# Layer stack of FFN, mLSTM, window attention, HGRN and compressed attention blocks

A Trainium2 kernel in raw Bass, and a series of changes to it. Each change is traced through the code, then its result is given.

The kernel walks PLAN step by step and records instructions into one queue per engine: PE, DVE, ACT, Pool and a load queue. A recorded instruction can yield a token, a pair of semaphore name and count, and a later instruction that is handed this token waits for the count. Activations stay in SBUF as `xr` plus the split pair `xh` and `xl`, eight chunks of 128 rows by 512 tokens, and matmul results go through eight PSUM banks. Both attention loops are software pipelines over 32 units: first computes scores, second the exponentials, scale the normalisation on Pool, third the transposes and fourth the product with the values. Each `Buf` keeps in `free` the tokens of its last users, and the next writer waits on them.

## The inputs

The reference program's inputs, by name, type and shape:

~~~text
x: float32 [1, 512, 1024]
ffn_w_in: float32 [2, 2, 1024, 5632]
ffn_w_out: float32 [2, 2, 2816, 1024]
ln_g: float32 [2, 3, 1024]
ln_b: float32 [2, 3, 1024]
ml_w_in: float32 [1, 1024, 3088]
ml_gate_b: float32 [1, 16]
ml_norm_g: float32 [1, 1024]
ml_w_out: float32 [1, 1024, 1024]
at_w_in: float32 [1, 1024, 1536]
at_sink: float32 [1, 16]
at_w_out: float32 [1, 1024, 1024]
w_in_2: float32 [2, 1024, 3352]
w_out_2: float32 [2, 1024, 1024]
hg_lb_logits_2: float32 [2, 512]
hg_gnorm_2: float32 [2, 128]
q_gain_2: float32 [2, 64]
k_gain_2: float32 [2, 3, 64]
cmp_pe_k_2: float32 [2, 32, 64]
cmp_w1_k_2: float32 [2, 2048, 256]
cmp_w2_k_2: float32 [2, 256, 64]
cmp_pe_v_2: float32 [2, 32, 64]
cmp_w1_v_2: float32 [2, 2048, 256]
cmp_w2_v_2: float32 [2, 256, 64]
w_ffn_in_2: float32 [2, 1024, 5632]
w_ffn_out_2: float32 [2, 2816, 1024]
norm_mix_2: float32 [2, 1024]
norm_ffn_2: float32 [2, 1024]
~~~

## The kernel

This version passes the check below. Parts that the changes do not touch are left out, as marked.

~~~python
from contextlib import ExitStack
import numpy as np
import concourse.bass as bass
from concourse import mybir
P = 128
T = 512
D = 1024
KD = D // P
FF = 2816
KF = FF // P
ALPHA = 4 ** 0.25
LN_EPS = 1e-5
RMS_EPS = 1e-6
NEG = -1e30
UT = 8
NRAW = 5
NW = 4
NLD = 4
AHEAD = 2
ALU = mybir.AluOpType
ACT = mybir.ActivationFunctionType
AX = mybir.AxisListType.X
# ... lines 23 to 25 left out
V_LNG, V_LNB = 0, 48
V_EPS = 96
V_GB = 100
V_MNG = 104
V_SINK = 112
V_LB = 128
V_HGN = 144
V_QG, V_KG = 146, 148
V_NM, V_NF = 156, 172
V_N = 192
# ... lines 36 to 74 left out
def table_spans():
    at, spans = 0, {}
    for k, v in lay_tables().items():
        spans[k] = (at, v.shape[1])
        at += v.shape[1]
    return spans, at
SPANS, TABLE_N = table_spans()
MARKS = []
class Queue:
    def __init__(self, sem):
        self.sem = sem
        self.n = 0
        self.items = []
        self.seen = {}
    def wait(self, waits):
        for w in waits:
            if w is None:
                continue
            if isinstance(w, (list, tuple)) and not (len(w) == 2 and isinstance(w[0], str)):
                self.wait(w)
                continue
            sem, value = w
            if self.seen.get(sem, 0) < value:
                self.seen[sem] = value
                self.items.append(("wait", sem, value))
    def put(self, fn, waits, signal=True):
        self.wait(waits)
# ... lines 102 to 115 left out
class Vec(Queue):
    def tt(self, out, a, b, op, *w):
        return self.put(lambda e: e.tensor_tensor(out, a, b, op), w)
    def ts(self, out, a, s1, op0, *w, s2=None, op1=None):
        if op1 is None:
            return self.put(lambda e: e.tensor_scalar(out, a, s1, None, op0), w)
        return self.put(lambda e: e.tensor_scalar(out, a, s1, s2, op0, op1), w)
    def stt(self, out, a, s, b, op0, op1, *w):
        return self.put(lambda e: e.scalar_tensor_tensor(out=out, in0=a, scalar=s, in1=b, op0=op0, op1=op1), w)
    def copy(self, out, a, *w):
        return self.put(lambda e: e.tensor_copy(out, a), w)
    def recip(self, out, a, *w):
        return self.put(lambda e: e.reciprocal(out, a), w)
    def scan(self, out, a, b, op0, op1, *w):
        return self.put(lambda e: e.tensor_tensor_scan(out, a, b, 0.0, op0, op1), w)
    def maxneg(self, out, a, *w):
        return self.put(lambda e: e.tensor_reduce(out, a, AX, ALU.max, negate=True), w)
    def pick(self, out, mask, a, *w):
        return self.put(lambda e: e.copy_predicated(out, mask, a), w)
    def fill(self, out, v, *w):
        return self.put(lambda e: e.memset(out, v), w)
class Act(Queue):
    def act(self, out, a, func, *w, scale=1.0, bias=0.0, total=None):
        if total is None:
            return self.put(lambda e: e.activation(out, a, func, bias=bias, scale=scale), w)
        return self.put(lambda e: e.activation(out, a, func, bias=bias, scale=scale, accum_out=total), w)
    def copy(self, out, a, *w):
        return self.put(lambda e: e.activation(out, a, ACT.Copy), w)
class Pe(Queue):
    def mm(self, out, l, r, start, stop, *w, signal=False):
        return self.put(lambda e: e.matmul(out, l, r, start=start, stop=stop), w, signal)
    def turn(self, out, a, ident, *w, signal=False):
        return self.put(lambda e: e.transpose(out, a, ident), w, signal)
class Buf:
    def __init__(self, ap):
        self.ap = ap
        self.free = []
def f32(ap):
    return ap.bitcast(F32)
# ... lines 155 to 164 left out
def run_all(g):
    for _ in g:
        pass
def build(nc, xin, wst, vec, tab, mats_in, out, plan):
    with ExitStack() as ctx:
        def sem(name):
            return ctx.enter_context(nc.semaphore(name))
        def sb(name, shape, dt=F32, scope=ctx):
            return scope.enter_context(nc.sbuf_tensor(name, shape, dt))
# ... lines 174 to 180 left out
        ps = ctx.enter_context(nc.psum_tensor("ps", [P, 8, 512], F32))
# ... lines 182 to 191 left out
        ident, mean1024 = res[:, 0:P], res[:, P:2 * P]
        def table(tile, first, last=None):
            a = SPANS[first][0]
            z = sum(SPANS[last or first])
            return load(tile, tab[:, a:z])
        loads = [0]
        def load(dst, src, *w):
            i, n = loads[0] % NLD, loads[0] // NLD
            loads[0] += 1
            sp.wait([w, (f"ld{i}", 16 * n) if n else None])
            sp.items.append(("dma", lambda e: e.dma_start(dst, src), f"ld{i}"))
            return (f"ld{i}", 16 * (n + 1))
# ... lines 204 to 220 left out
        def fetch(u):
            while fetched[0] <= u and fetched[0] < n_units:
                landed[fetched[0]] = prep(fetched[0])
                fetched[0] += 1
# ... lines 225 to 235 left out
        tile_n = [0]
        def gemm(kt, hi, lo, out, waits, *w, first=True, last=True, n=None):
            tok = None
            for k in range(kt):
# ... lines 240 to 245 left out
                wh, wl = whi[s][:, j * P:(j + 1) * P], wlo[s][:, j * P:(j + 1) * P]
                a = first and k == 0
                b = last and k == kt - 1
                pe.mm(out, wh, hi(k), a, False, need, waits(k), *(w if k == 0 else ()))
# ... lines 250 to 276 left out
        def spawn(g, now=False):
            if now:
                next(g, None)
            pending.append(g)
        def tick():
            for g in list(pending):
                if next(g, "end") == "end":
                    pending.remove(g)
        def drain():
            while pending:
                tick()
        def take(free):
            while not free:
                yield
            return free.pop(0)
        st = {"xr": [None] * KD, "x": [[] for _ in range(KD)], "xused": None, "ticks": (3,)}
        rot = [0]
        def next_bank(k=4):
            b = bank[rot[0] % k]
            rot[0] += 1
            return b
        def xk(k):
            return st["x"][k]
        def project(b):
            t = gemm(KD, lambda k: xh[:, k, :], lambda k: xl[:, k, :], b.ap, xk, b.free)
            st["xused"] = t
            tick()
            return t
# ... lines 305 to 319 left out
        def prescale():
            for k in range(KD):
                st["xr"][k] = pool.ts(xr[:, k, :], xr[:, k, :], ALPHA, ALU.mult, st["xr"][k], s2=1.0, op1=ALU.mult)
        class Norm:
            def __init__(self, square):
                self.square = square
                self.acc = tmp[4]
                self.tok = None
            def add(self, k, t):
                z = xr[:, k, :]
                if self.square:
                    if k == 0:
                        self.tok = act.act(self.acc.ap, z, ACT.Square, t, self.acc.free)
                    else:
                        s = tmp[k % 2]
                        a = act.act(s.ap, z, ACT.Square, t, s.free)
                        self.tok = pool.tt(self.acc.ap, self.acc.ap, s.ap, ALU.add, a, self.tok)
                        s.free = [self.tok]
                elif k == 0:
                    self.tok = pool.put(lambda e: e.tensor_copy(self.acc.ap, z), [t, self.acc.free])
                else:
                    self.tok = pool.tt(self.acc.ap, self.acc.ap, z, ALU.add, t, self.tok)
        def layer_norm(nm, l, scale_next):
            b = next_bank()
# ... lines 344 to 361 left out
            for k in range(KD):
                g, o = vc[:, V_LNG + 8 * l + k:V_LNG + 8 * l + k + 1], vc[:, V_LNB + 8 * l + k:V_LNB + 8 * l + k + 1]
                n = dve.tt(xr[:, k, :], xr[:, k, :], rc.ap, ALU.mult, r)
                a = act.act(xh[:, k, :], xr[:, k, :], ACT.Identity, n, st["xused"], scale=g, bias=o)
                y = dve.ts(xr[:, k, :], xr[:, k, :], g, ALU.mult, a, n, s2=o, op1=ALU.add)
                d = dve.tt(xl[:, k, :], xr[:, k, :], f32(xh[:, k, :]), ALU.subtract, y, st["xused"])
# ... lines 368 to 372 left out
        def rms_norm(nm, col):
# ... lines 374 to 381 left out
            for k in range(KD):
                g = vc[:, col + k:col + k + 1]
                s = tmp[k % 2]
                n = dve.tt(s.ap, xr[:, k, :], rc.ap, ALU.mult, r, st["xr"][k], s.free)
                a = act.act(xh[:, k, :], s.ap, ACT.Copy, n, st["xused"], scale=g)
                d = dve.stt(xl[:, k, :], s.ap, g, f32(xh[:, k, :]), ALU.mult, ALU.subtract, a, n, st["xused"])
                s.free = [d]
                st["x"][k] = [a, d]
            rc.free = [d]
        def residual(k, b, t, by, nm):
            d = dve.stt(xr[:, k, :], b.ap, by, xr[:, k, :], ALU.mult, ALU.add, t, st["xr"][k])
            b.free = [d]
            st["xr"][k] = d
            if nm is not None:
                nm.add(k, d)
# ... lines 397 to 429 left out
        def to_tokens(dst, src, b, *w):
            for i in range(4):
                t = pe.turn(b.ap[:, i * P:(i + 1) * P], src[:, i * P:(i + 1) * P], ident, *(list(w) + b.free if i == 0 else []), signal=(i == 3))
            c = dve.copy(dst, b.ap.rearrange("p (i f) -> p i f", i=4), t)
            b.free = [c]
            return t, c
        def mark(name):
            MARKS.append((name, sum(x[0] == "do" for x in pe.items)))
        def fence(last=None):
            if last is None:
                last = [(q.sem, q.n) for q in (pe, act, dve, pool) if q.n]
            for q in (pe, act, dve, pool, sp):
                q.wait(list(last))
        def col(c, n=1, rows=slice(0, P)):
            return vc[rows, c:c + n]
        def over(ap, n):
            return ap[:, None, :].broadcast_to([ap.shape[0], n, ap.shape[1]])
        def along(ap, n):
            return ap[:, :, None].broadcast_to([ap.shape[0], ap.shape[1], n])
        def zeros(places):
            for x in places:
                t = pool.fill(x, 0.0, (pool.sem, pool.n))
            return t
        def store_parts(k, src, *w):
            a = act.copy(xh[:, k, :], src, *w)
            d = dve.tt(xl[:, k, :], src, f32(xh[:, k, :]), ALU.subtract, a, *w)
            st["x"][k] = [a, d]
            return d
        def mlstm():
            fence(mem_free)
            scope = ExitStack()
            def bufs(name, n, shape):
                return [Buf(sb(f"m{name}{i}", shape, F32, scope)) for i in range(n)]
            qb, kb, vb = bufs("q", 2, [P, T]), bufs("k", 2, [P, T]), bufs("v", 2, [P, 4, 2 * P])
            og = sb("mo", [P, 8, T], F32, scope)
            hs = sb("mh", [P, 8, T], F32, scope)
            tb = sb("mtb", [P, 4 * P], F32, scope)
            le, ge, one, mean256 = (tb[:, i * P:(i + 1) * P] for i in range(4))
            ct = table(tb[:, :], "mle", "mean256")
            rows = [sb(f"mr{i}", [64, T], F32, scope) for i in range(3)]
            nM, nm, fx = (r[:, :] for r in rows)
# ... lines 471 to 476 left out
            def gates(b, t):
# ... lines 478 to 485 left out
                a = act.act(e1[0:64, :], f[0:64, :], ACT.Abs, d)
                a = act.act(e2[0:64, :], e1[0:64, :], ACT.Exp, a, scale=-1.0)
                d = dve.ts(e2[0:64, :], e2[0:64, :], 1.0, ALU.add, a)
                a = act.act(e1[0:64, :], e2[0:64, :], ACT.Ln, d)
                d = dve.stt(f[0:64, :], f[0:64, :], 0.0, e1[0:64, :], ALU.min, ALU.subtract, a)
                d1 = dve.fill(e2[0:64, :], 1.0)
                yield
                dve.scan(e1[0:32, :], e2[0:32, :], f[0:32, :], ALU.mult, ALU.add, d, d1)
# ... lines 494 to 569 left out
            def finish(h, r, acc, e, a2, t):
# ... lines 571 to 577 left out
                for c in range(2):
# ... lines 579 to 583 left out
                    else:
                        s = yield from take(temps)
                        y2 = dve.tt(s.ap, acc[c].ap, s1.ap, ALU.mult, y, s.free)
                        acc[c].free = [y2]
                        g = pool.tt(o, o, s.ap, ALU.add, y2, done["h", 2 * h + c])
                        s.free = [g]
                        temps.append(s)
# ... lines 591 to 624 left out
                temps.append(s)
            def copied(b, t, dst, scale, key):
                done[key] = act.act(dst.ap[:, :], b.ap, ACT.Copy, t, dst.free, scale=scale)
                b.free = [done[key]]
            for h in range(4):
# ... lines 630 to 644 left out
                if h:
                    while ("n", 2 * h - 1) not in done and len(pending) > 6:
                        tick()
                spawn(mix(h))
            for c in range(8):
# ... lines 650 to 653 left out
                done["o", c] = a
                for x in range(c + 1):
                    if ("m", x) not in done and ("n", x) in done:
                        done["m", x] = pool.tt(hs[:, x, :], hs[:, x, :], og[:, x, :], ALU.mult, done["n", x], done["o", x])
            mark('ml drain')
            drain()
            for c in range(8):
                if ("m", c) not in done:
                    done["m", c] = dve.tt(hs[:, c, :], hs[:, c, :], og[:, c, :], ALU.mult, done["n", c], done["o", c])
                d = store_parts(c, hs[:, c, :], done["m", c], st["xused"])
            st["ticks"] = (3,)
            scope.close()
            mem_free[:] = [d, st["x"][7]]
        def window():
            fence(mem_free)
            scope = ExitStack()
            q = sb("wq", [P, 8, T], F32, scope)
            kz = sb("wk", [P, 2, 2, T], F32, scope)
            zero = zeros([kz[64 - 64 * g:128 - 64 * g, g, :, :] for g in range(2)])
            vt = sb("wv", [P, 4, 2 * P], F32, scope)
            dist = sb("wd", [P, 3 * P], F32, scope)
            ct = table(dist[:, :], "dist")
            sx = [Buf(sb(f"ws{i}", [P, 2, 3 * P], F32, scope)) for i in range(2)]
            pp = [Buf(sb(f"wp{i}", [P, 2, 3 * P], F32, scope)) for i in range(4)]
            pt = [Buf(sb(f"wt{i}", [P, 2, 3 * P], F32, scope)) for i in range(2)]
            nsink = sb("wns", [P, 16], F32, scope)
            small = [Buf(sb(f"wm{i}", [P, 16], F32, scope)) for i in range(3)]
            ns = dve.ts(nsink[:, :], col(V_SINK, 16), -1.0, ALU.mult, s2=1.0, op1=ALU.mult)
            bs = [next_bank(), next_bank()]
            ts = pair(*bs)
            for c in range(2):
                bs[c].free = [act.copy(kz[0:64, 0, c, :], bs[c].ap[0:64, :], ts[c]),
                              dve.copy(kz[64:128, 1, c, :], bs[c].ap[64:128, :], ts[c])]
            for c in range(2):
                b = next_bank()
                t = project(b)
                s = tmp[c % 2]
# ... lines 691 to 694 left out
            for c in range(8):
                b = next_bank()
                t = project(b)
                a = act.act(q[:, c, :], b.ap, ACT.Copy, t, scale=0.125)
                b.free = [a]
            pe.wait([a, d, zero])
            dve.wait([ct, ns])
            mark('win mix')
            units = [(t, i) for t in range(8) for i in range(4)]
            stage = {}
            def first(n):
                t, i = units[n]
                j0, j1 = max(0, i - 1), min(3, i + 1)
                for g in range(2):
                    b = bank[2 * (n % 2) + g]
                    x = pe.mm(b.ap[:, 0:(j1 - j0 + 1) * P], q[:, t, i * P:(i + 1) * P],
                              kz[:, g, t // 4, j0 * P:(j1 + 1) * P], True, True, b.free, signal=True)
                stage[n] = x
            def second(n):
                t, i = units[n]
                j0, j1 = max(0, i - 1), min(3, i + 1)
                w = (j1 - j0 + 1) * P
                at = (j0 - i + 1) * P
                s, p, m = sx[n % 2], pp[n % 4], small[n % 3]
                for g in range(2):
                    slope = float(np.float32(2.0 ** (-8.0 * (WIN_ORDER[2 * t + g] + 1) / 16)))
                    b = bank[2 * (n % 2) + g]
                    d = dve.stt(s.ap[:, g, 0:w], dist[:, at:at + w], -slope, b.ap[:, 0:w], ALU.mult, ALU.add, stage[n], s.free)
                    b.free = [d]
                nm, sums, es = m.ap[:, 0:2], m.ap[:, 2:4], m.ap[:, 4:6]
                d = dve.maxneg(nm, s.ap[:, :, 0:w], d, m.free)
                d = dve.tt(nm, nm, nsink[:, 2 * t:2 * t + 2], ALU.min, d)
                d2 = dve.tt(es, nm, col(V_SINK + 2 * t, 2), ALU.add, d)
                for g in range(2):
                    a = act.act(p.ap[:, g, 0:w], s.ap[:, g, 0:w], ACT.Exp, d, p.free, bias=nm[:, g:g + 1], total=sums[:, g:g + 1])
                s.free = [a]
                stage[n] = act.act(es, es, ACT.Exp, d2)
            def scale(n):
                t, i = units[n]
                w = (min(3, i + 1) - max(0, i - 1) + 1) * P
                p, m = pp[n % 4], small[n % 3]
                sums, es = m.ap[:, 2:4], m.ap[:, 4:6]
                d = dve.tt(sums, sums, es, ALU.add, stage[n])
                d = dve.recip(sums, sums, d)
                d2 = pool.ts(p.ap[:, 0, 0:w], p.ap[:, 0, 0:w], sums[:, 0:1], ALU.mult, d, s2=1.0, op1=ALU.mult)
                d3 = pool.ts(p.ap[:, 1, 0:w], p.ap[:, 1, 0:w], sums[:, 1:2], ALU.mult, d, s2=1.0, op1=ALU.mult)
                m.free = [d2, d3]
                stage[n] = [d2, d3]
            def third(n):
                t, i = units[n]
                nk = min(3, i + 1) - max(0, i - 1) + 1
                p, y = pp[n % 4], pt[n % 2]
                for g in range(2):
                    b = bank[4 + g]
                    for j in range(nk):
                        x = pe.turn(b.ap[:, j * P:(j + 1) * P], p.ap[:, g, j * P:(j + 1) * P], ident, stage[n], b.free, signal=(j == nk - 1))
                    if g:
                        z = dve.copy(y.ap[:, g, 0:nk * P], b.ap[:, 0:nk * P], x, y.free)
                    else:
                        z = act.copy(y.ap[:, g, 0:nk * P], b.ap[:, 0:nk * P], x, y.free)
                    b.free = [z]
                    stage[n, g] = z
                p.free = [x]
            def fourth(n):
                t, i = units[n]
                j0, j1 = max(0, i - 1), min(3, i + 1)
                b, y = bank[6 + t % 2], pt[n % 2]
                for g in range(2):
                    for j in range(j0, j1 + 1):
                        at = (t // 4) * P + 64 * g
                        x = pe.mm(b.ap[64 * g:64 * g + 64, i * P:(i + 1) * P], vt[:, j, at:at + 64],
                                  y.ap[:, g, (j - j0) * P:(j - j0 + 1) * P], j == j0, j == j1, stage[n, g],
                                  b.free, signal=(g == 1 and j == j1))
                y.free = [x]
                if i == 3:
                    b.free = [store_parts(t, b.ap, x, st["xused"])]
                    b.free += st["x"][t]
            first(0)
            for n in range(len(units) + 4):
                if n + 1 < len(units):
                    first(n + 1)
                if n < len(units):
                    second(n)
                if 0 <= n - 1 < len(units):
                    scale(n - 1)
                if 0 <= n - 4:
                    fourth(n - 4)
                if 0 <= n - 3 < len(units):
                    third(n - 3)
            scope.close()
            mem_free[:] = b.free
        class Hgrn:
            def __init__(self, l, hres, scope, banks, temps):
                self.l, self.hres, self.banks, self.temps = l, hres, banks, temps
                def bufs(name, n, shape):
                    return [Buf(sb(f"h{name}{l}{i}", shape, F32, scope)) for i in range(n)]
                self.q, self.k, self.b = bufs("q", 2, [P, T]), bufs("k", 2, [P, T]), bufs("b", 2, [P, T])
                self.v = bufs("v", 2, [P, 4, P])
                self.x, self.qe, self.ke = bufs("x", 3, [P, T]), bufs("qe", 2, [P, T]), bufs("ke", 2, [P, T])
                self.ad, self.ao = bufs("ad", 2, [P, T]), bufs("ao", 1, [P, 6 * P])
                tb = sb(f"htb{l}", [P, 6 * P + T], F32, scope)
                self.lbs = lbs = sb(f"hlb{l}", [P, 48], F32, scope)
                self.ct = table(tb[:, :], "lv16", "keep")
# ... lines 798 to 813 left out
                self.lb_ok = dve.ts(c[7], c[6], -1.0, ALU.mult, d, s2=1.0, op1=ALU.add)
                self.chain = [dve.fill(x.ap[:, :], 0.0) for x in self.ad]
                self.off = [None] * 4
                self.count = [0] * 4
# ... lines 818 to 854 left out
            def level(self, h, half, x):
# ... lines 856 to 859 left out
                if half:
                    d = dve.tt(v(x.ap[:, :]), v(bh.ap[:, :]), along(v(bh.ap[:, :])[:, :, half - 1], 2 * half), ALU.subtract, self.done["b", h], x.free)
                    act.act(v(x.ap[:, :])[:, :, 0:half], v(x.ap[:, :])[:, :, 0:half], ACT.Exp, d, scale=-1.0)
                    a = act.act(v(x.ap[:, :])[:, :, half:], v(x.ap[:, :])[:, :, half:], ACT.Exp)
                    yield
                    qq = yield from take(self.qe)
                    ek = yield from take(self.ke)
                    d1 = dve.tt(qq.ap[:, :], q.ap[:, :], x.ap[:, :], ALU.mult, a, self.done["q", h], qq.free)
                    d2 = pool.tt(ek.ap[:, :], k.ap[:, :], x.ap[:, :], ALU.mult, a, self.done["k", h], ek.free)
                    x.free = [d1, d2]
                    self.x.append(x)
# ... lines 871 to 902 left out
            def between(self, h, x, x2):
# ... lines 904 to 912 left out
                ek = yield from take(self.ke)
                d1 = pool.tt(ek.ap[:, 0:384], k.ap[:, 0:384], x.ap[:, 0:384], ALU.mult, a0, ek.free)
                d2 = dve.tt(qq.ap[:, 0:384], q.ap[:, P:T], x2.ap[:, 0:384], ALU.mult, a, qq.free)
                d3 = pool.ts(ek.ap[:, 384:T], ek.ap[:, 0:P], lbs[:, 33:34], ALU.mult, d1, a, s2=1.0, op1=ALU.mult)
                d4 = dve.ts(qq.ap[:, 384:T], qq.ap[:, 256:384], lbs[:, 34:35], ALU.mult, d2, s2=1.0, op1=ALU.mult)
                x.free = x2.free = [d3, d4]
# ... lines 919 to 923 left out
                K = lambda i: ek.ap[:, i * P:(i + 1) * P]
                Q = lambda i: qq.ap[:, i * P:(i + 1) * P]
# ... lines 926 to 974 left out
            b.free = [a]
            yield
            pb = yield from take(banks)
            for i in range(4):
                t = pe.turn(pb.ap[:, i * P:(i + 1) * P], s.ap[:, i * P:(i + 1) * P], ident, a, pb.free, signal=(i == 3))
            s.free = [t]
            temps.append(s)
            yield
            c = dve.copy(dst, pb.ap.rearrange("p (i f) -> p i f", i=4), t, dbuf.free)
            pb.free = [c]
            banks.append(pb)
            done[key] = c
        class Attention:
            def __init__(self, l, scope, early, banks, temps):
                self.l, self.banks, self.temps = l, banks, temps
                self.q = sb(f"nq{l}", [P, 4, T], F32, scope)
                self.kz = sb(f"nk{l}", [P, 2, 2, T], F32, scope)
                self.vt = sb(f"nv{l}", [P, 2, 4, P], F32, scope)
                tb = sb(f"ntb{l}", [P, 5 * P + 2 * T], F32, scope)
                self.mats = sb(f"nm{l}", [P, 2, 160], F32, scope)
                self.kc = sb(f"nkc{l}", [P, 2, 32], F32, scope)
                self.zero = zeros([x for g in range(2) for x in (self.kz[64 - 64 * g:128 - 64 * g, g, :, :], self.kc[64 - 64 * g:128 - 64 * g, g, :])])
                self.vcm = sb(f"nvc{l}", [32, P], F32, scope)
                self.gt = sb(f"ng{l}", [P, 4, 24], F32, scope)
                self.st1 = sb(f"ns{l}", [P, 80], F32, scope)
                self.le, self.rotm, self.mean64, self.cneg, self.cone = (tb[:, i * P:(i + 1) * P] for i in range(5))
                self.ct = [table(tb[:, :], "le", "sin"), load(self.mats[:, :, :], mats_in[l].rearrange("c p n -> p c n"))]
                self.cos, self.sin = tb[:, 5 * P:5 * P + T], tb[:, 5 * P + T:]
                self.xx = sb(f"nx{l}", [P, 16, 62], F32, early)
                self.xxh = sb(f"nxh{l}", [P, 16, 62], F32R, early)
                self.xxl = sb(f"nxl{l}", [P, 16, 62], F32R, early)
                self.hid = sb(f"nh{l}", [P, 2, 62], F32, early)
                self.cc = sb(f"nc{l}", [P, 2, T], F32, early)
                self.qg = dve.ts(self.st1[:, 0:1], col(V_QG + l), 0.125, ALU.mult, s2=1.0, op1=ALU.mult)
                self.done = {}
            def head_norm(self, dst, src, gain, c, s, n, t, b, home, key):
                s0 = yield from take(self.temps)
                s1 = yield from take(self.temps)
                a = act.act(s0.ap[:, 0:n], src, ACT.Square, t, s0.free)
                yield
                b2 = yield from take(self.banks)
                m = pe.mm(b2.ap[:, 0:n], self.mean64, s0.ap[:, 0:n], True, True, a, b2.free, self.ct, signal=True)
                yield
                a = act.act(s1.ap[:, 0:n], b2.ap[:, 0:n], ACT.Sqrt, m, s1.free, bias=col(V_EPS + 1))
                b2.free = [a]
                self.banks.append(b2)
                d = dve.recip(s1.ap[:, 0:n], s1.ap[:, 0:n], a)
                d = dve.stt(s0.ap[:, 0:n], src, gain, s1.ap[:, 0:n], ALU.mult, ALU.mult, d, m, self.qg)
                b.free = [d]
                if home is not None:
                    home.append(b)
                yield
                b3 = yield from take(self.banks)
                m = pe.mm(b3.ap[:, 0:n], self.rotm, s0.ap[:, 0:n], True, True, d, b3.free, signal=True)
                d1 = pool.tt(s0.ap[:, 0:n], s0.ap[:, 0:n], c, ALU.mult, m, self.ct)
                yield
                d2 = dve.tt(s1.ap[:, 0:n], b3.ap[:, 0:n], s, ALU.mult, m, self.ct)
                b3.free = [d2]
                self.banks.append(b3)
                if isinstance(dst, list):
                    d = [dve.tt(dst[g], s0.ap[64 * g:64 * g + 64, 0:n], s1.ap[64 * g:64 * g + 64, 0:n], ALU.add, d1, d2) for g in range(2)]
                else:
                    d = dve.tt(dst, s0.ap[:, 0:n], s1.ap[:, 0:n], ALU.add, d1, d2)
                s0.free = s1.free = [d]
                self.temps += [s0, s1]
                self.done[key] = d
            def compress(self, c):
# ... lines 1042 to 1045 left out
                for g in range(2):
                    rg = slice(64 * g, 64 * g + 64)
                    src = self.cc[rg, c, :].rearrange("p (n c) -> p c n", c=16)
                    pos = self.mats[rg, c, 0:32]
                    for par in range(2):
                        for up in range(2):
                            o = self.xx[64 * par:64 * par + 64, 8 * up:8 * up + 8, 31 * g:31 * g + 31]
                            y = dve.tt(o, src[:, par::2, up:up + 31], along(pos[:, 16 * up + par:16 * up + 16:2], 31), ALU.add, d, used, self.ct)
                    yield
                a = act.copy(self.xxh[:, :, :], self.xx[:, :, :], y, used)
                y = dve.tt(self.xxl[:, :, :], self.xx[:, :, :], f32(self.xxh[:, :, :]), ALU.subtract, a, used)
                self.done["x", c] = [a, y]
            def plain(self, c):
                b = next_bank(2)
                t = project(b)
                self.done["c", c] = act.copy(self.cc[:, c, :], b.ap, t)
                b.free = [self.done["c", c]]
            def key(self, c):
                b = next_bank(2)
                t = project(b)
                spawn(self.freed(b, [self.kz[64 * g:64 * g + 64, g, c, :] for g in range(2)], col(V_KG + 4 * self.l + 1 + c), t, ("k", c)), now=True)
            def query(self, c):
                b = next_bank(2)
                t = project(b)
                spawn(self.freed(b, self.q[:, c, :], self.st1[:, 0:1], t, ("q", c)), now=True)
            def freed(self, b, dst, gain, t, key):
                s = yield from take(self.temps)
                a = act.copy(s.ap, b.ap, t, s.free)
                b.free = [a]
                yield from self.head_norm(dst, s.ap, gain, self.cos, self.sin, T, a, s, self.temps, key)
            def value(self, c):
                b = next_bank(2)
                t = project(b)
                spawn(transposed(Buf(None), self.vt[:, c, :, :], b, t, self.banks, self.temps, self.done, ("v", c)), now=True)
            def gates(self):
                b = next_bank(2)
                t = project(b)
                spawn(self.gate_task(b, t), now=True)
# ... lines 1084 to 1097 left out
            def hidden(self, c):
# ... lines 1099 to 1102 left out
                for hh in range(2):
                    b = next_bank(2)
                    t = gemm(16, lambda k: self.xxh[:, k, :], lambda k: self.xxl[:, k, :], b.ap[:, 0:62], lambda k: w, b.free)
                    h = act.act(self.hid[:, hh, :], b.ap[:, 0:62], ACT.Silu, t, self.done.get("hid"))
                    b.free = [h]
                    tick()
                self.done["cfree", 1] = t
                spawn(self.second_layer(c, h))
            def second_layer(self, c, h):
# ... lines 1112 to 1114 left out
                for g in range(2):
                    for hh in range(2):
                        t = pe.mm(b.ap[64 * g:64 * g + 64, 0:31], w2[:, hh, :], self.hid[:, hh, 31 * g:31 * g + 31], hh == 0, hh == 1, h, b.free, self.ct, signal=True)
                self.done["hid"] = t
                if c == 0:
                    yield from self.head_norm([self.kc[64 * g:64 * g + 64, g, 0:31] for g in range(2)], b.ap[:, 0:31], col(V_KG + 4 * self.l), self.cos[:, 31::16], self.sin[:, 31::16], 31, t, b, self.banks, "kc")
                    return
                yield
# ... lines 1123 to 1135 left out
        def attend(o, scope):
            l, q, kz, vt, kc, vcm, gt, st1, le, cneg, cone = o.l, o.q, o.kz, o.vt, o.kc, o.vcm, o.gt, o.st1, o.le, o.cneg, o.cone
            pc = sb(f"npc{l}", [P, 32, 31], F32, scope)
            pct = sb(f"npt{l}", [32, 32, P], F32, scope)
# ... lines 1140 to 1145 left out
            for hf in range(2):
                b = bank[hf]
                for t in range(4):
                    for i in range(4):
                        at = 4 * t + i
                        x = pe.mm(b.ap[:, 32 * at:32 * at + 31], q[:, t, i * P:(i + 1) * P], kc[:, hf, 0:31], True, True, b.free, signal=True)
                p3 = pc[:, 16 * hf:16 * hf + 16, :]
                s3 = b.ap.rearrange("p (u n) -> p u n", n=32)[:, :, 0:31]
# ... lines 1154 to 1160 left out
                a = act.act(p3, p3, ACT.Exp, y)
                y = dve.put(lambda e, s=s, p3=p3: e.tensor_reduce(s, p3, AX, ALU.add), [a])
                y = dve.recip(s, s, y)
                for u in range(4):
                    head = 4 * hf + u
                    w = dve.tt(s[:, 4 * u:4 * u + 4], s[:, 4 * u:4 * u + 4], gt[:, :, 3 * head], ALU.mult, y, gt_ok)
                y = dve.tt(p3, p3, along(s, 31), ALU.mult, w)
                c1 = cone.rearrange("p (i n) -> p i n", n=32)[:, :, 0:31]
                for u in range(4):
                    y2 = dve.tt(p3[:, 4 * u:4 * u + 4, :], p3[:, 4 * u:4 * u + 4, :], c1, ALU.mult, y)
                for u in range(4):
                    b = bank[4 + u]
                    for i in range(4):
                        x = pe.turn(b.ap[0:31, i * P:(i + 1) * P], p3[:, 4 * u + i, :], ident, y2, b.free, signal=True)
                    z = act.copy(pct[0:31, 16 * hf + 4 * u:16 * hf + 4 * u + 4, :], b.ap[0:31, :].rearrange("p (i f) -> p i f", i=4), x)
                    b.free = [z]
            pe.wait([z, o.zero])
            mark('att')
            units = [(t, g, i) for t in range(4) for i in (0, 1, 2, 3) for g in range(2)]
            stage = {}
            def first(n):
                t, g, i = units[n]
                for br in range(2):
                    b = bank[2 * (n % 2) + br]
                    stage[n] = pe.mm(b.ap[:, 0:(i + 1) * P], q[:, t, i * P:(i + 1) * P],
                                     kz[:, g, br, 0:(i + 1) * P], True, True, b.free, signal=True)
            def second(n):
                t, g, i = units[n]
                head = t + 4 * g
                w = (i + 1) * P
                two = ps[:, 2 * (n % 2):2 * (n % 2) + 2, :]
                pair = (bank[2 * (n % 2)], bank[2 * (n % 2) + 1])
                p, m = pp[n % 4], small[n % 3]
                nm, sums = m.ap[:, 0:2], m.ap[:, 2:4]
                d = dve.tt(two[:, :, i * P:w], two[:, :, i * P:w], over(le, 2), ALU.add, stage[n])
                d = dve.maxneg(nm, two[:, :, 0:w], d, m.free)
                for br in range(2):
                    a = act.act(p.ap[:, br, 0:w], two[:, br, 0:w], ACT.Exp, d, p.free, bias=nm[:, br:br + 1], total=sums[:, br:br + 1])
                for b in pair:
                    b.free = [a]
                stage[n] = a
            def scale(n):
                t, g, i = units[n]
                head = t + 4 * g
                w = (i + 1) * P
                p, m = pp[n % 4], small[n % 3]
                sums = m.ap[:, 2:4]
                d = dve.recip(sums, sums, stage[n])
                d = dve.tt(sums, sums, gt[:, i, 3 * head + 1:3 * head + 3], ALU.mult, d)
                d2 = pool.ts(p.ap[:, 0, 0:w], p.ap[:, 0, 0:w], sums[:, 0:1], ALU.mult, d, s2=1.0, op1=ALU.mult)
                d3 = pool.ts(p.ap[:, 1, 0:w], p.ap[:, 1, 0:w], sums[:, 1:2], ALU.mult, d, s2=1.0, op1=ALU.mult)
                m.free = [d2, d3]
                stage[n] = [d2, d3]
            def third(n):
                t, g, i = units[n]
                p, y = pp[n % 4], pt[n % 2]
                for br in range(2):
                    b = bank[4 + br]
                    for j in range(i + 1):
                        x = pe.turn(b.ap[:, j * P:(j + 1) * P], p.ap[:, br, j * P:(j + 1) * P], ident, stage[n], b.free, signal=(j == i))
                    w = (i + 1) * P
                    z = (dve if br else act).copy(y.ap[:, br, 0:w], b.ap[:, 0:w], x, y.free)
                    b.free = [z]
                    stage[n, br] = z
                p.free = [x]
            def fourth(n):
                t, g, i = units[n]
                b, y = bank[6 + t % 2], pt[n % 2]
                o = b.ap[64 * g:64 * g + 64, i * P:(i + 1) * P]
                pe.mm(o, vcm[0:31, 64 * g:64 * g + 64], pct[0:31, 16 * g + 4 * t + i, :], True, False, b.free)
                for br in range(2):
                    for j in range(i + 1):
                        end = br == 1 and j == i
                        x = pe.mm(o, vt[:, br, j, 64 * g:64 * g + 64], y.ap[:, br, j * P:(j + 1) * P], False, end, stage[n, br], signal=end)
                y.free = [x]
                if i == 3 and g == 1:
                    b.free = [store_parts(4 + t, b.ap, x, st["xused"])]
                    b.free += st["x"][4 + t]
            for n in range(len(units) + 4):
                if n < len(units):
                    first(n)
                    second(n)
                if 0 <= n - 1 < len(units):
                    scale(n - 1)
                if 0 <= n - 4:
                    fourth(n - 4)
                if 0 <= n - 3 < len(units):
                    third(n - 3)
        def nsa(l):
            fence(mem_free)
            outer = ExitStack()
            banks, temps = bank[2:8], tmp[0:5]
            scope = ExitStack()
            o = Attention(l, outer, scope, banks, temps)
            hres = sb(f"hres{l}", [P, 4, T], F32, scope)
            hg = Hgrn(l, hres, scope, banks, temps)
            o.done["cfree", 0] = None
            mark('nsa proj')
            st["ticks"] = (2, 5)
            hg.project(0)
            o.plain(0)
            o.plain(1)
            spawn(o.compress(0))
            o.key(0)
            o.value(0)
            hg.project(1)
            o.key(1)
            o.value(1)
            o.gates()
            o.query(0)
            hg.project(2)
            spawn(o.compress(1))
            o.query(1)
            o.query(2)
            o.query(3)
            hg.project(3)
            mark('compress')
            o.hidden(0)
            o.hidden(1)
            mark('drain')
            drain()
            st["ticks"] = (3,)
            for h in range(4):
                d = store_parts(h, hres[:, h, :], st["xused"], hg.done["o", h])
            fence()
            scope.close()
            scope = ExitStack()
            attend(o, scope)
            fence()
            scope.close()
            outer.close()
        for step in plan:
            kind, args = step[0], step[1:]
            mark(kind)
            nm = None
            if kind == "scale":
                prescale()
            elif kind == "ffn_ln":
# ... lines 1299 to 1342 left out
        def _(e):
            for kind, a, b in sp.items:
                if kind == "wait":
                    e.wait_ge(sems[a], b)
                else:
                    a(e).then_inc(sems[b], 16)
        @block.tensor
        def _(e):
            pe.play(e, sems)
        @block.vector
        def _(e):
            dve.play(e, sems)
        @block.scalar
        def _(e):
            act.play(e, sems)
        @block.gpsimd
        def _(e):
            pool.play(e, sems)
PLAN = [("scale",), ("ffn_ln", 0, True), ("mlstm", 1), ("ffn_ln", 2, True), ("ffn_ln", 3, True), ("window", 4),
        ("ffn_ln", 5, False), ("rms", V_NM), ("nsa", 0, V_NF), ("ffn_rms", V_NM + 8), ("nsa", 1, V_NF + 8), ("ffn_end",)]
# ... lines 1363 to 1372 left out
def head_pairs(order, dim=64):
    return np.concatenate([np.arange(h * dim, (h + 1) * dim) for h in order])
WIN_ORDER = [h for t in range(8) for h in ((t % 4) + 8 * (t // 4), (t % 4) + 4 + 8 * (t // 4))]
NSA_ORDER = [h for t in range(4) for h in (t, 4 + t)]
def stream(inp, plan):
    parts = []
    def ffn(w_in, w_out):
        w = columns(w_in).reshape(2, KF, KD, P, P)
        parts.append(w.transpose(1, 0, 2, 3, 4).reshape(-1, P, P))
        parts.append(columns(w_out))
# ... lines 1383 to 1420 left out
def vectors(inp):
    v = np.zeros((P, V_N), np.float32)
    def put(at, a):
        a = np.asarray(a).reshape(-1, P)
        v[:, at:at + a.shape[0]] = a.T
# ... lines 1426 to 1433 left out
    for l in range(2):
        put(V_LB + 4 * l, inp["hg_lb_logits_2"][l])
        v[:, V_HGN + l] = inp["hg_gnorm_2"][l]
        v[:, V_QG + l] = np.tile(inp["q_gain_2"][l], 2)
        for b in range(3):
            v[:, V_KG + 4 * l + b] = np.tile(inp["k_gain_2"][l, b], 2)
# ... lines 1440 to 1442 left out
def small_mats(inp):
    m = np.zeros((2, 2, P, 32 + 128), np.float32)
    for l in range(2):
        for i, n in enumerate("kv"):
            m[l, i, :, :32] = np.tile(inp[f"cmp_pe_{n}_2"][l].T, (2, 1))
            m[l, i, :, 32:] = inp[f"cmp_w2_{n}_2"][l].reshape(2, P, 64).transpose(1, 0, 2).reshape(P, 128)
    return m
# ... lines 1450 to 1458 left out
def kernel(**inputs):
# ... lines 1460 to 1466 left out
    args = [nc.dram_tensor(k, a.shape, _mybir.dt.float32, kind="ExternalInput").ap() for k, a in arrays.items()]
    args.append(nc.dram_tensor("out_0", [D, T], _mybir.dt.float32, kind="ExternalOutput").ap())
# ... lines 1469 to 1472 left out
~~~

## The check

Each version is built for the chip and then run in the instruction-level simulator with its race detector on. The run must end, and the outputs must be finite and agree with the reference within bounds. A version can fail by a data race (a PSUM bank conflict among them), a semaphore race, a deadlock, NaN or inf, wrong values, a read of memory that it has not written, or a refusal by the build. The simulator fills memory that was never written with NaN and refuses most reads of bytes that still belong to an earlier tile.

## Change 1, to the kernel above

~~~diff
--- before.py
+++ after.py
@@ -773,10 +773,10 @@
             for n in range(len(units) + 4):
                 if n + 1 < len(units):
                     first(n + 1)
+                if 0 <= n - 1 < len(units):
+                    scale(n - 1)
                 if n < len(units):
                     second(n)
-                if 0 <= n - 1 < len(units):
-                    scale(n - 1)
                 if 0 <= n - 4:
                     fourth(n - 4)
                 if 0 <= n - 3 < len(units):
@@ -1176,7 +1176,7 @@
                     b.free = [z]
             pe.wait([z, o.zero])
             mark('att')
-            units = [(t, g, i) for t in range(4) for i in (0, 1, 2, 3) for g in range(2)]
+            units = [(t, g, i) for t in range(4) for i in range(4) for g in range(2)]
             stage = {}
             def first(n):
                 t, g, i = units[n]
@@ -1236,12 +1236,14 @@
                 if i == 3 and g == 1:
                     b.free = [store_parts(4 + t, b.ap, x, st["xused"])]
                     b.free += st["x"][4 + t]
+            first(0)
             for n in range(len(units) + 4):
-                if n < len(units):
-                    first(n)
-                    second(n)
+                if n + 1 < len(units):
+                    first(n + 1)
                 if 0 <= n - 1 < len(units):
                     scale(n - 1)
+                if n < len(units):
+                    second(n)
                 if 0 <= n - 4:
                     fourth(n - 4)
                 if 0 <= n - 3 < len(units):
~~~

In window the call to scale(n - 1) moves ahead of second(n), and attend takes the same order with first issued one unit ahead; its units list is respelled with range(4). Two things are to be checked: whether first(n + 1) in attend overwrites its bank pair only after second(n - 1) has finished with it, and whether the waits of scale(n - 1) can be met before second(n) is issued.

first(n + 1) writes `bank[2 * (n % 2) + br]` taken at n + 1, the same pair as unit n - 1. second(n - 1) was issued one iteration earlier: DVE adds `le`, `dve.maxneg` follows, both Exps wait on its token `d`, and the second Exp's token becomes `b.free` of both banks. Every ACT instruction signals, so that count includes the first Exp. The matmuls of first take `b.free`, so PE holds until the pair's last reader is done. Unit n sits in the other two banks.

scale(n - 1) opens with a DVE wait on `stage[n - 1]`: the last Exp in attend, the Exp of `es` in window. Both were issued in iteration n - 1. They need DVE results that stand ahead of scale(n - 1) on DVE's queue, and `p.free` from third(n - 5), issued in iteration n - 2. No wait points at second(n), so no circle closes. second(n) uses `small[n % 3]`, released by scale(n - 3), while scale(n - 1) uses another buffer. The respelled list holds the same 32 triples, and n = 35 reaches fourth(31).

Verdict: it passes the check.

Result: the version passed the check.

## Change 2, to the kernel above

~~~diff
--- before.py
+++ after.py
@@ -1236,16 +1236,16 @@
                 if i == 3 and g == 1:
                     b.free = [store_parts(4 + t, b.ap, x, st["xused"])]
                     b.free += st["x"][4 + t]
-            for n in range(len(units) + 4):
+            for n in range(len(units) + 3):
                 if n < len(units):
                     first(n)
                     second(n)
                 if 0 <= n - 1 < len(units):
                     scale(n - 1)
-                if 0 <= n - 4:
-                    fourth(n - 4)
-                if 0 <= n - 3 < len(units):
-                    third(n - 3)
+                if 0 <= n - 3:
+                    fourth(n - 3)
+                if 0 <= n - 2 < len(units):
+                    third(n - 2)
         def nsa(l):
             fence(mem_free)
             outer = ExitStack()
~~~

In attend's unit loop, third and fourth each run one iteration earlier relative to first and second, and the loop has one iteration fewer. Two things are to be checked: whether third(n - 2) transposes pp only after both pool multiplies of scale(n - 2) are complete, and whether fourth(n - 3) reads each pt buffer before third(n - 2) and later calls refill it.

scale(n - 2) is issued in iteration n - 1 and ends with `stage[n] = [d2, d3]`, the tokens of the Pool multiplies of `p.ap[:, 0, 0:w]` and `p.ap[:, 1, 0:w]`. third(n - 2) follows in iteration n, and each `pe.turn` takes that list, so PE waits for both multiplies. second(n) rewrites `pp[n % 4]` with `p.free` of third(n - 4), issued in iteration n - 2.

pt has two buffers. In iteration n, fourth(n - 3) reads the one that third(n - 3) filled an iteration earlier, and its matmuls wait on `stage[n, br]`, the copy of their half. third(n - 2) then fills the other buffer, waiting on the `y.free` of fourth(n - 4). The buffer of unit n - 3 is refilled by third(n - 1) in iteration n + 1, which waits on `y.free = [x]`. The Trainium skill's TensorE page says that matmuls complete in program order, so the last matmul's token covers every read.

The loop runs n = 0 to 34: scale reaches unit 31 at 32, third at 33, fourth at 34.

Verdict: it passes the check.

Result: the version passed the check.

## Change 3, to the kernel above

~~~diff
--- before.py
+++ after.py
@@ -1236,7 +1236,7 @@
                 if i == 3 and g == 1:
                     b.free = [store_parts(4 + t, b.ap, x, st["xused"])]
                     b.free += st["x"][4 + t]
-            for n in range(len(units) + 4):
+            for n in range(len(units) + 3):
                 if n < len(units):
                     first(n)
                     second(n)
~~~

The loop over units in attend runs for len(units) + 3 iterations instead of len(units) + 4, with the offsets of scale, third and fourth kept. Two things are to be checked: whether scale and third are still called for every entry of units, and whether fourth is called for every entry, so that each store_parts call on xh and xl is made.

units has 4 × 4 × 2 = 32 entries, and the loop now runs n = 0 to 34. `if 0 <= n - 1 < len(units):` lets scale reach index 31 at n = 32. `if 0 <= n - 3 < len(units):` lets third reach 31 at n = 34. Both still cover every unit.

fourth stands behind `if 0 <= n - 4:`, so its last index is 30. In units g varies fastest, then i, then t, so index 31 is t = 3, g = 1, i = 3. It is the only unit with t = 3 that meets `if i == 3 and g == 1:`. `store_parts(4 + t, b.ap, x, st["xused"])` is therefore never called for chunk 7, and the finished part of bank 7 stays in PSUM.

nsa stores chunks 0 to 3 and attend now only 4 to 6. In the first nsa, `xh[:, 7, :]` and `xl[:, 7, :]` keep what rms_norm wrote for k = 7. Those bytes are written and finite, and `fence()` after attend orders the queues. They hold the normalised layer input in place of the attention output of heads 3 and 7, so the values are wrong.

Verdict: it gives wrong values.

Result: the version gave wrong values.

~~~text
output 0 (1, 512, 1024): relative error 6.431e-01 (under 2e-2 is asked for); farthest at (0, 115, 776): -2.215548515319824 for 3.338155508041382
~~~
